# Split-precision matmuls stream their moving columns and outputs in reverse order, and two small SBUF buffers change place in the allocation order

A Trainium2 kernel in raw Bass, reviewed for correctness before it was run.

## The reference

~~~python
import jax, jax.numpy as jnp
from jax import lax
import numpy as np
D_MODEL = 1024
BATCH = 1
SEQ = 256
DEPTH = 2
CHUNK = 64
HEAD_DIM = 64
N_MIXERS = 4
HEADS_PER_GROUP = 4
GROUP_W = HEADS_PER_GROUP * HEAD_DIM
D_MIX = N_MIXERS * GROUP_W
Q_BLOCK = 128
SWA_KV_HEADS = 2
SWA_WINDOW_CHUNKS = 2
KV_W_SWA = SWA_KV_HEADS * HEAD_DIM
CHUNK_LEFT = 8
REL_CLIP = 128
ALIBI_MAX_BIAS = 8.0
D_FF_DENSE = 2816
N_EXPERTS = 8
TOP_K = 2
D_FF_EXPERT = 3584
RMS_EPS = 1e-6
COL_SIZES = (GROUP_W, GROUP_W, GROUP_W,
             GROUP_W, KV_W_SWA, KV_W_SWA,
             GROUP_W, GROUP_W, GROUP_W,
             GROUP_W, GROUP_W, GROUP_W, HEADS_PER_GROUP)
IN_COLS = sum(COL_SIZES)
kernel_name = "hybrid_chunk_causal_parallel_heads_moe"
def rms_norm(x, g):
    xf = x.astype(jnp.float32)
    y = xf * lax.rsqrt(jnp.mean(xf * xf, axis=-1, keepdims=True) + RMS_EPS)
    return (y * g.astype(jnp.float32)).astype(x.dtype)
def _split_cols(h):
    outs, off = [], 0
    for n in COL_SIZES:
        outs.append(h[..., off:off + n])
        off += n
    return outs
def _heads(t, n):
    return t.reshape(t.shape[0], t.shape[1], n, HEAD_DIM)
def _alibi_slopes(n):
    return jnp.exp2(-ALIBI_MAX_BIAS * jnp.arange(1, n + 1, dtype=jnp.float32) / n)
def _chunk_band(x, n_chunks):
    Bn, S = x.shape[0], x.shape[1]
    nC = S // CHUNK
    xc = x.reshape((Bn, nC, CHUNK) + x.shape[2:])
    pad = jnp.zeros((Bn, n_chunks - 1) + xc.shape[2:], x.dtype)
    xp = jnp.concatenate([pad, xc], axis=1)
    band = jnp.stack([xp[:, i:i + nC] for i in range(n_chunks)], axis=2)
    return band.reshape((Bn, nC, n_chunks * CHUNK) + x.shape[2:])
def _band_valid(nC, n_chunks):
    key_chunk = jnp.arange(nC)[:, None] - (n_chunks - 1) + jnp.arange(n_chunks * CHUNK)[None, :] // CHUNK
    return key_chunk >= 0
def stick_breaking_attention(q, k, v):
    Bn, S, H, d = q.shape
    nb = S // Q_BLOCK
    scale = d ** -0.5
    qb = q.reshape(Bn, nb, Q_BLOCK, H, d).transpose(1, 0, 2, 3, 4)
    s_idx = jnp.arange(S)
    def block(args):
        qi, b = args
        t_idx = b * Q_BLOCK + jnp.arange(Q_BLOCK)
        z = jnp.einsum('bqhd,bshd->bhqs', qi, k).astype(jnp.float32) * scale
        strict = s_idx[None, :] < t_idx[:, None]
        log_1m = jnp.where(strict, jax.nn.log_sigmoid(-z), 0.0)
        suffix = lax.cumsum(log_1m, axis=3, reverse=True) - log_1m
        w = jnp.where(strict, jnp.exp(jax.nn.log_sigmoid(z) + suffix), 0.0)
        return jnp.einsum('bhqs,bshd->bqhd', w.astype(v.dtype), v)
    out = lax.map(block, (qb, jnp.arange(nb)))
    return out.transpose(1, 0, 2, 3, 4).reshape(Bn, S, H, d)
def sliding_window_sink_attention(q, k, v, sinks, slopes):
    Bn, S, Hq, d = q.shape
    Hkv = k.shape[2]
    G = Hq // Hkv
    nC = S // CHUNK
    n = SWA_WINDOW_CHUNKS
    W = n * CHUNK
    qc = q.reshape(Bn, nC, CHUNK, Hkv, G, d)
    kb = _chunk_band(k, n)
    vb = _chunk_band(v, n)
    rel = (n - 1) * CHUNK + jnp.arange(CHUNK)[:, None] - jnp.arange(W)[None, :]
    alibi = (-slopes[:, None, None] * jnp.abs(rel).astype(jnp.float32)[None]).reshape(Hkv, G, CHUNK, W)
    logits = jnp.einsum('bcqhgd,bckhd->bchgqk', qc, kb).astype(jnp.float32) * (d ** -0.5) + alibi
    logits = jnp.where(_band_valid(nC, n)[None, :, None, None, None, :], logits, -jnp.inf)
    sink = jnp.broadcast_to(sinks.astype(jnp.float32).reshape(1, 1, Hkv, G, 1, 1), logits.shape[:-1] + (1,))
    p = jax.nn.softmax(jnp.concatenate([logits, sink], axis=-1), axis=-1)[..., :W]
    out = jnp.einsum('bchgqk,bckhd->bcqhgd', p.astype(v.dtype), vb)
    return out.reshape(Bn, S, Hq, d)
def chunked_relpos_attention(q, k, v, rel_table):
    Bn, S, H, d = q.shape
    nC = S // CHUNK
    n = CHUNK_LEFT + 1
    W = n * CHUNK
    qc = q.reshape(Bn, nC, CHUNK, H, d)
    kb = _chunk_band(k, n)
    vb = _chunk_band(v, n)
    rel = (n - 1) * CHUNK + jnp.arange(CHUNK)[:, None] - jnp.arange(W)[None, :]
    idx = jnp.clip(rel, -REL_CLIP, REL_CLIP) + REL_CLIP
    bias = jnp.take(rel_table, idx, axis=1).astype(jnp.float32)
    logits = jnp.einsum('bcqhd,bckhd->bchqk', qc, kb).astype(jnp.float32) * (d ** -0.5) + bias
    logits = jnp.where(_band_valid(nC, n)[None, :, None, None, :], logits, -jnp.inf)
    p = jax.nn.softmax(logits, axis=-1)
    out = jnp.einsum('bchqk,bckhd->bcqhd', p.astype(v.dtype), vb)
    return out.reshape(Bn, S, H, d)
def forgetting_attention(q, k, v, log_f):
    Bn, S, H, d = q.shape
    nb = S // Q_BLOCK
    scale = d ** -0.5
    c = lax.cumsum(log_f, axis=1).transpose(0, 2, 1)
    qb = q.reshape(Bn, nb, Q_BLOCK, H, d).transpose(1, 0, 2, 3, 4)
    cb = c.reshape(Bn, H, nb, Q_BLOCK).transpose(2, 0, 1, 3)
    s_idx = jnp.arange(S)
    def block(args):
        qi, ci, b = args
        t_idx = b * Q_BLOCK + jnp.arange(Q_BLOCK)
        logits = jnp.einsum('bqhd,bshd->bhqs', qi, k).astype(jnp.float32) * scale
        logits = logits + ci[..., None] - c[:, :, None, :]
        logits = jnp.where(s_idx[None, :] <= t_idx[:, None], logits, -jnp.inf)
        p = jax.nn.softmax(logits, axis=-1)
        return jnp.einsum('bhqs,bshd->bqhd', p.astype(v.dtype), v)
    out = lax.map(block, (qb, cb, jnp.arange(nb)))
    return out.transpose(1, 0, 2, 3, 4).reshape(Bn, S, H, d)
def swiglu(h, w_gate, w_up, w_down):
    return (jax.nn.silu(h @ w_gate) * (h @ w_up)) @ w_down
def moe_swiglu(h, w_router, w_gate, w_up, w_down):
    Bn, S, D = h.shape
    t = h.reshape(-1, D)
    logits = (t @ w_router).astype(jnp.float32)
    top_val, top_idx = lax.top_k(logits, TOP_K)
    top_w = jax.nn.softmax(top_val, axis=-1)
    gates = jnp.sum(jax.nn.one_hot(top_idx, N_EXPERTS, dtype=jnp.float32) * top_w[..., None], axis=1)
    y = jnp.zeros_like(t)
    for e in range(N_EXPERTS):
        y = y + gates[:, e:e + 1].astype(t.dtype) * swiglu(t, w_gate[e], w_up[e], w_down[e])
    return y.reshape(Bn, S, D)
def setup_inputs(seed: int = 0) -> dict:
    key = jax.random.key(seed)
    ks = jax.random.split(key, 20)
    n_dense = (DEPTH + 1) // 2
    n_moe = DEPTH // 2
    nrm = jax.random.normal
    f32 = jnp.float32
    return {
        "x": nrm(ks[0], (BATCH, SEQ, D_MODEL), f32),
        "g_mix": 1.0 + 0.02 * nrm(ks[1], (DEPTH, D_MODEL), f32),
        "w_in": nrm(ks[2], (DEPTH, D_MODEL, IN_COLS), f32) * D_MODEL ** -0.5,
        "b_f": jnp.linspace(2.0, 6.0, HEADS_PER_GROUP, dtype=f32)[None, :] + 0.1 * nrm(ks[3], (DEPTH, HEADS_PER_GROUP), f32),
        "g_q": 1.0 + 0.02 * nrm(ks[4], (DEPTH, 3, HEAD_DIM), f32),
        "g_k": 1.0 + 0.02 * nrm(ks[5], (DEPTH, 3, HEAD_DIM), f32),
        "swa_sinks": 0.5 * nrm(ks[6], (DEPTH, HEADS_PER_GROUP), f32),
        "rel_bias": 0.5 * nrm(ks[7], (DEPTH, HEADS_PER_GROUP, 2 * REL_CLIP + 1), f32),
        "g_out": 1.0 + 0.02 * nrm(ks[8], (DEPTH, N_MIXERS, GROUP_W), f32),
        "w_out": nrm(ks[9], (DEPTH, D_MIX, D_MODEL), f32) * D_MIX ** -0.5,
        "g_ffn": 1.0 + 0.02 * nrm(ks[10], (DEPTH, D_MODEL), f32),
        "w_ff_gate": nrm(ks[11], (n_dense, D_MODEL, D_FF_DENSE), f32) * D_MODEL ** -0.5,
        "w_ff_up": nrm(ks[12], (n_dense, D_MODEL, D_FF_DENSE), f32) * D_MODEL ** -0.5,
        "w_ff_down": nrm(ks[13], (n_dense, D_FF_DENSE, D_MODEL), f32) * D_FF_DENSE ** -0.5,
        "w_router": nrm(ks[14], (n_moe, D_MODEL, N_EXPERTS), f32) * D_MODEL ** -0.5,
        "w_exp_gate": nrm(ks[15], (n_moe, N_EXPERTS, D_MODEL, D_FF_EXPERT), f32) * D_MODEL ** -0.5,
        "w_exp_up": nrm(ks[16], (n_moe, N_EXPERTS, D_MODEL, D_FF_EXPERT), f32) * D_MODEL ** -0.5,
        "w_exp_down": nrm(ks[17], (n_moe, N_EXPERTS, D_FF_EXPERT, D_MODEL), f32) * D_FF_EXPERT ** -0.5,
    }
def reference(x, g_mix, w_in, b_f, g_q, g_k, swa_sinks, rel_bias, g_out, w_out, g_ffn,
              w_ff_gate, w_ff_up, w_ff_down, w_router, w_exp_gate, w_exp_up, w_exp_down):
    H = HEADS_PER_GROUP
    slopes = _alibi_slopes(H)
    for l in range(DEPTH):
        h = rms_norm(x, g_mix[l])
        qa, ka, va, qb, kb, vb, qc, kc, vc, qd, kd, vd, fd = _split_cols(h @ w_in[l])
        oa = stick_breaking_attention(_heads(qa, H), _heads(ka, H), _heads(va, H))
        ob = sliding_window_sink_attention(rms_norm(_heads(qb, H), g_q[l, 0]),
                                           rms_norm(_heads(kb, SWA_KV_HEADS), g_k[l, 0]),
                                           _heads(vb, SWA_KV_HEADS), swa_sinks[l], slopes)
        oc = chunked_relpos_attention(rms_norm(_heads(qc, H), g_q[l, 1]),
                                      rms_norm(_heads(kc, H), g_k[l, 1]),
                                      _heads(vc, H), rel_bias[l])
        log_f = jax.nn.log_sigmoid(fd.astype(jnp.float32) + b_f[l].astype(jnp.float32))
        od = forgetting_attention(rms_norm(_heads(qd, H), g_q[l, 2]),
                                  rms_norm(_heads(kd, H), g_k[l, 2]),
                                  _heads(vd, H), log_f)
        Bn, S = x.shape[0], x.shape[1]
        groups = [rms_norm(o.reshape(Bn, S, GROUP_W), g_out[l, i]) for i, o in enumerate((oa, ob, oc, od))]
        x = x + jnp.concatenate(groups, axis=-1) @ w_out[l]
        h2 = rms_norm(x, g_ffn[l])
        if l % 2 == 0:
            i = l // 2
            x = x + swiglu(h2, w_ff_gate[i], w_ff_up[i], w_ff_down[i])
        else:
            i = l // 2
            x = x + moe_swiglu(h2, w_router[i], w_exp_gate[i], w_exp_up[i], w_exp_down[i])
    return x
_drawn_inputs = setup_inputs
def setup_inputs(seed=0):
    import zlib
    import numpy as np
    out = dict(_drawn_inputs(seed))
    spreads = {}
    factors = {'g_q': 2.763, 'swa_sinks': 4.963}
    for name, (base, spread) in spreads.items():
        noise = np.random.default_rng([zlib.crc32(name.encode()), seed]).standard_normal(out[name].shape)
        drawn = base * np.exp(spread * noise) if base else spread * noise
        out[name] = __import__('jax').numpy.asarray(drawn.astype(out[name].dtype))
    for name, factor in factors.items():
        out[name] = (out[name] * factor).astype(out[name].dtype)
    return out
~~~

## The kernel before

This version passed the check below.

Parts that the change does not touch are left out, as marked.

~~~python
from contextlib import ExitStack
import numpy as np
import concourse.bass as bass
from concourse import mybir
ALU = mybir.AluOpType
ACT = mybir.ActivationFunctionType
AX = mybir.AxisListType
F32 = mybir.dt.float32
F32R = mybir.dt.float32r
I32 = mybir.dt.int32
ds = bass.ds
P = 128
T = 256
NT = T // P
D = 1024
KD = D // P
L = 2
H = 4
HD = 64
GW = H * HD
EPS = 1e-6
SCALE = HD ** -0.5
NEG = -1e30
FD = 2816
FE = 3584
E = 8
CLIP = 128
RB = 2 * CLIP + 1
EXT = 384
SC = 3 * P
ORDER = ["D", "A", "C", "B"]
COL0 = {"A": 0, "B": 768, "C": 1280, "D": 2048}
COLS = {"A": 768, "B": 512, "C": 768, "D": 772}
CAT = {"A": 0, "B": 1, "C": 2, "D": 3}
QK = {"B": 0, "C": 1, "D": 2}
YB = (6, 4)
UNIT = 4096
LINE = 128
def whole_lines(floats):
    return -(-floats // LINE) * LINE
WIN = [{}, {}]
_at = 0
# ... lines 43 to 49 left out
HANKEL = [_at, WIN[1]["A"] + KD * COLS["A"]]
SETS = [[(8, 2, 3), (0, 1, 6)], [(4, 5, 0), (2, 3, 6)]]
HIGH = [(4, 5, 7), (1, 8, 7)]
UNITS = {g: [(0, 512, 0), (0, 512, 1)] + ([] if g == "B" else [(512, COLS[g] - 512, 0), (512, COLS[g] - 512, 1)])
         for g in ORDER}
FT = 512
QUARTERS = 4
FILLS = [
# ... lines 58 to 62 left out
FILL = {name: n for n, name in enumerate(FILLS)}
NFILL = len(FILLS)
assert NFILL % 2 == 0
PROJECTIONS = [
    ("D", 0), ("D", 1), ("D", 2), ("D", 3), ("A", 0), ("A", 1), ("A", 2), ("A", 3), ("C", 0), ("C", 1), ("C", 2),
    ("B", 0), ("B", 1), ("C", 3)]
PUNIT = {unit: n for n, unit in enumerate(PROJECTIONS)}
ALL_PROJECTED = {g: max(n for (group, _), n in PUNIT.items() if group == g) for g in ORDER}
SPLIT = ["A", "C", "B"]
ALL_SPLIT = max(PUNIT[g, 1] for g in SPLIT)
NQ = 4 * len(SPLIT)
NPU = len(PUNIT)
NPF = NPU + 2
SUSE = {n: i for i, n in enumerate(["Dsum", "D", "Az", "Aw", "C", "B", "out"])}
NSU = len(SUSE)
C_ID, C_UP, C_NEGLOW = 0, 128, 128 + 257
C_AMASK = C_NEGLOW + 256
C_ANEG, C_CAUSAL, C_BLOCK = C_AMASK + SC, C_AMASK + 2 * SC, C_AMASK + 3 * SC
C_ALIBI = C_AMASK + 4 * SC
C_IOTA = C_ALIBI + H * SC
C_REV = C_IOTA + P
C_TOK = C_REV + E
C_ALL = C_TOK + NT
G_MIX, G_FFN, G_OUT, G_Q, G_K = 0, L * KD, 2 * L * KD, 3 * L * KD, 3 * L * KD + 3 * L
G_ALL = G_K + 3 * L
NORMED = {(g, u): n for n, (g, u) in enumerate((g, u) for g in ORDER if g != "A" for u in range(2))}
SOFT = [g for g in ORDER if g != "A"]
FIRST_OUT = [("D", 0), ("A", 0)]
LAST_OUT = [("B", 1), ("C", 1)]
EXPS = {"D": 0, "A": H, "C": H + 1, "B": 2 * H + 1}
NEXP = 3 * H + 1
R_MASK, R_COUNT, R_DIFF, R_ALL = (9, 19), 22, 24, 31
def shape_constants():
# ... lines 96 to 113 left out
    c[:, C_TOK:C_TOK + NT] = np.arange(P)[:, None] + P * np.arange(NT)[None]
    return c
def trunk(nc, x_in, g_mix, w_in, b_f, g_q, g_k, swa_sinks, rel_bias, g_out, w_out, g_ffn,
          w_ff_gate, w_ff_up, w_ff_down, w_router, w_exp_gate, w_exp_up, w_exp_down, consts, out):
    with ExitStack() as ctx:
        def sb(name, shape, dt=F32):
            return ctx.enter_context(nc.sbuf_tensor(name, shape, dt))
        def sem(name):
            return ctx.enter_context(nc.semaphore(name))
        def sb_both(name, shape):
            with nc.sbuf_tensor(name, shape, F32) as plain:
                pass
            return plain, ctx.enter_context(nc.sbuf_tensor(name + "_rounded", shape, F32R))
        ext = nc.dram_tensor("ext_rel_bias", [L, H, EXT], F32).ap()
        normed = nc.dram_tensor("normed_rows", [T, D], F32).ap()
        kept = nc.dram_tensor("expert_rows", [(E - 1) * P, D], F32).ap()
        with nc.sbuf_tensor("wmem", [P, 9 * UNIT], F32) as wmem:
            pass
        low_win = [{}, {}]
        for l, g in ((l, g) for l in range(L) for g in SPLIT):
            with ExitStack() as below:
                if WIN[l][g]:
                    below.enter_context(nc.sbuf_tensor(f"below_{l}_{g}", [P, WIN[l][g]], F32))
                low = below.enter_context(nc.sbuf_tensor(f"low_{l}_{g}", [P, KD * COLS[g]], F32R))
            low_win[l][g] = low[:].rearrange("p (k c) -> p k c", k=KD)
        units_r = [sb(f"unit_{u}_rounded", [P, UNIT], F32R) for u in range(9)]
        x = sb("x", [P, NT, D])
        xs = sb("xs", [P, NT, D])
        hT, hT_r = sb_both("hT", [P, KD, T])
        qkT, qkT_r = sb_both("qkT", [P, 2, 4, T])
        vbuf, vbuf_r = sb_both("vbuf", [P, 2, NT, GW])
        stage, stage_r = sb_both("stage", [P, NT, 512])
        sq = sb("sq", [P, 512])
        obuf = sb("obuf", [P, NT, GW])
        osq = sb("osq", [P, NT, GW])
        grow = osq[0:G_ALL, NT - 1, GW - P:GW]
        con = sb("con", [P, C_ALL])
        gT = sb("gT", [P, G_ALL])
        picked = sb("picked", [P, E], I32)
        spot = sb("spot", [P, 2, NT], I32)
        base = sb("base", [P, NT, E])
        chosen = sb("chosen", [P, NT, E])
        place = sb("place", [P, 2, NT])
        hit = sb("hit", [P, 2, NT])
        share = sb("share", [P, 2, NT])
        other = sb("other", [P, NT])
        bfr = sb("bfr", [P, L, H])
        sink = sb("sink", [P, L, NT, H])
        nsink = sb("nsink", [P, L, NT, H])
        wr = sb("wr", [P, KD, E])
        mhalf = sb("mhalf", [P, 8])
        ssx = sb("ssx", [P, NT])
        rx0 = sb("rx0", [P, NT])
        rx = sb("rx", [P, 2 * L, NT])
        ssq = sb("ssq", [P, 2, 8])
        rq0 = sb("rq0", [P, 2, 8])
        rq = sb("rq", [P, 2, 8])
        sso = sb("sso", [P, NT])
        ro0 = sb("ro0", [P, NT])
        ro = sb("ro", [P, NT])
        fraw = sb("fraw", [P, NT, H])
        fu = sb("fu", [P, NT, H])
        fa = sb("fa", [P, NT, H])
        fe = sb("fe", [P, NT, H])
        fl = sb("fl", [P, NT, H])
        fr = sb("fr", [P, NT, H])
        fsp = sb("fsp", [P, NT, H])
        nm = sb("nm", [P, NT * H])
        rsum = sb("rsum", [P, NT * H])
        rinv = sb("rinv", [P, NT * H])
        esink = sb("esink", [P, NT * H])
        lg2 = sb("lg2", [P, NT, E])
        tmp = sb("tmp", [P, NT, E])
        one1 = sb("one1", [P, NT, E])
# ... lines 188 to 201 left out
        ps = ctx.enter_context(nc.psum_tensor("ps", [P, 8, 512], F32))
        def scratch(l, n, size=H * SC):
            at = WIN[l]["D"] + n * H * SC
            return wmem[:, at:at + size]
        assert 4 * H * SC <= KD * COLS["D"]
        Lbufs, L2s, pTs, tabCs = [[scratch(l, n).rearrange("p (h c) -> p h c", h=H) for l in range(L)] for n in range(4)]
# ... lines 208 to 214 left out
        def all_t(a):
            return a.rearrange("p (k t) -> p k t", t=T)
        def slots(a, part):
            return a[:, part * KD * P:(part + 1) * KD * P].rearrange("p (k t) -> p k t", t=P)
        qf_r = qkT_r[:].rearrange("p a b t -> p (a b t)")
        xh_r = all_t(qf_r)
# ... lines 221 to 234 left out
        def win(l, g):
            return wmem[:, WIN[l][g]:WIN[l][g] + KD * COLS[g]].rearrange("p (k c) -> p k c", k=KD)
        high_win = {g: units_r[u][:].rearrange("p (k c) -> p k c", k=KD) for g, u in (("A", 6), ("C", 7), ("B", 6))}
        xs_high = [all_t(units_r[8][:, 0:UNIT // 2]), all_t(units_r[1][:, UNIT // 2:UNIT])]
        xs_low = [all_t(units_r[8][:, UNIT // 2:UNIT]), all_t(units_r[5][:, UNIT // 2:UNIT])]
        def unit(u, k=KD, cols=FT):
            return wmem[:, u * UNIT:u * UNIT + k * cols].rearrange("p (k c) -> p k c", k=k)
        wo = wmem[:, 6 * UNIT:8 * UNIT].rearrange("p (k c) -> p k c", k=KD)
        s_x = [sem(f"x_{t}_loaded") for t in range(NT)]
# ... lines 244 to 337 left out
        def bank(name):
            return ps[:, 6 + FILL[name] % 2, :]
        def pbank(m):
            return ps[:, m % 2, :]
        DENSE_STEPS = FD // FT + 1
        EXPERT_STEPS = FE // FT
        assert FD == (DENSE_STEPS - 1) * FT + FT // 2 and DENSE_STEPS % 2 == 0 and EXPERT_STEPS % 2 == 1
        MOE_STEPS = E * EXPERT_STEPS
        def steps(eng, one, n, first, use, parity):
            peeled = n if n == DENSE_STEPS else n - 4
            for s in range(peeled):
                one(s, (parity + s) % 2, first + s, use + (parity + s) // 2, None)
            if peeled == n:
                return
            with eng.Fori(0, 2) as i:
                for s in (peeled, peeled + 1):
                    one(s, (parity + s) % 2, eng.snap(i * 2 + (first + s)), eng.snap(i + (use + (parity + s) // 2)), i)
        def pairs(eng, body):
            with eng.Fori(0, E // 2) as pair:
# ... lines 357 to 366 left out
        def unless_last(eng, s, n, loop, run):
            if loop is None:
                if s < n - 1:
                    run()
                return
            if s < n - 3:
                run()
                return
            with eng.If(loop < 1):
                run()
            eng.end_ifs()
        def next_expert(eng, pair, p, run):
            if p == 0:
                run()
                return
            with eng.If(pair < E // 2 - 1):
                run()
            eng.end_ifs()
        def hidden_cols(s, dense):
            return FT // 2 if dense and s == 1 else FT
        def weight(u, kind, cols):
            k, c = (KD, cols) if kind < 2 else (cols // P, D)
            return units_r[u][:, 0:k * c].rearrange("p (k c) -> p k c", k=k)
        def quarter_r(u, q, cols):
            n = KD * cols // QUARTERS
            return units_r[u][:, q * n:(q + 1) * n]
        def quarter(u, q, cols):
            n = KD * cols // QUARTERS
            return wmem[:, u * UNIT + q * n:u * UNIT + (q + 1) * n]
        def scale_qk(eng, l, gi, g, t):
            filled(eng, l, (g, "qk", t))
# ... lines 398 to 411 left out
        def table_rows(l):
            return bass.AP(tensor=ext.tensor, offset=ext.offset + l * H * EXT, ap=[[1, P], [EXT, H], [1, T]])
        block = ctx.enter_context(nc.Block())
        @block.sync
        def _(sp):
# ... lines 417 to 439 left out
            def twice(rows):
                return bass.AP(tensor=rows.tensor, offset=rows.offset, ap=[[HD, 3 * L], [0, 2], [1, HD]])
            load_x(0)
            sp.dma_start(con[:, 0:P], consts[:, 0:P]).then_inc(s_id, 16)
# ... lines 444 to 464 left out
            def first_steps(l, gate, up, down, second):
                cols = FT
                first, second_ = ((gate, 0), (up, 1)) if l else ((up, 1), (gate, 0))
                sp.wait_ge(pr_full, l * NPF + ALL_PROJECTED["A"] + 1)
                load_up(first[0], l, 0, first[1], 0, cols)
                sp.wait_ge(pr_full, l * NPF + PUNIT["C", 1] + 1)
                load_w_out(l, 1)
# ... lines 472 to 509 left out
                        continue
                    e, s = divmod(n, EXPERT_STEPS)
                    step_ = DENSE_STEPS + n
                    sp.wait_ge((g_full, u_full, d_full)[kind], step_ * 2 - 2)
                    if kind < 2:
                        load_up((w_exp_gate, w_exp_up)[kind][0, e], 1, n % 2, kind, s * FT)
                    else:
                        load_down(w_exp_down[0, e], 1, n % 2, s * FT)
            for n, (half, t) in enumerate((half, t) for half in range(2) for t in range(NT)):
                sp.wait_ge(x_added, 4 * E + n + 1)
                cols = slice(half * 512, (half + 1) * 512)
                sp.dma_start(out[0, t * P:(t + 1) * P, cols], x[:, t, cols]).then_inc(s_out, 16)
            sp.wait_ge(s_out, 16 * 2 * NT)
        @block.tensor
        def _(pe):
            ident = con[:, C_ID:C_ID + P]
            up = con[:, C_UP:C_UP + 257]
            neglow = con[:, C_NEGLOW:C_NEGLOW + 256]
            def open_fill(l, name):
                n = FILL[name]
                if n >= 2:
                    pe.wait_ge(tr_free[n % 2], l * (NFILL // 2) + n // 2)
            def norm(l, name, parts=range(4)):
                for i in parts:
                    t, half = i // 2, i % 2
                    if name == "x" and l == 0:
                        pe.wait_ge(s_x[t], 16)
                    elif name == "x":
                        pe.wait_ge(x_added, i + 1)
                    elif t == 0:
                        pe.wait_ge(pr_free[half], (l + 1) * (NPF // 2))
                    else:
                        pe.wait_ge(sc_free, (l + 1) * NSU)
                    open_fill(l, (name, i))
                    for b in range(4):
                        k = 4 * half + b
                        mm = pe.transpose(bank((name, i))[:, b * P:(b + 1) * P], x[:, t, k * P:(k + 1) * P], ident)
                    mm.then_inc(tr_full, 1)
            def project(l, g, u, halves=(0, 1)):
# ... lines 549 to 553 left out
                    if m >= 2:
                        pe.wait_ge(pr_free[m % 2], l * (NPF // 2) + m // 2)
                    if u == 0:
                        pe.wait_ge(s_win[g], 16 * (l + 1))
                    if u == 2 and g == "D":
                        pe.wait_ge(s_wd[1], 16 * (l + 1))
                    if g in SPLIT and u < 2:
                        pe.wait_ge(hx_low, NT * l + t + 1)
                for half in halves:
                    if half and m < NT:
                        emptied(pe, l, ("x", 2 * m + 1))
                    if half and u == 0 and g == "D":
                        pe.wait_ge(s_wd[0], 16 * (l + 1))
                    for k in range(4 * half, 4 * half + 4):
                        if g in SPLIT and u < 2:
                            if k % 2 == 0:
                                pe.wait_ge(w_low, NQ * l + 4 * SPLIT.index(g) + k // 2 + 1)
                            xh, xl = [part[l][:, k, t * P:(t + 1) * P] for part in (xs_high, xs_low)]
                            pe.matmul(pbank(m)[:, 0:cols], xh, high_win[g][:, k, :], start=(k == 0), stop=False)
                            pe.matmul(pbank(m)[:, 0:cols], xh, low_win[l][g][:, k, 0:cols], start=False, stop=False)
                            mm = pe.matmul(pbank(m)[:, 0:cols], xl, high_win[g][:, k, :], start=False, stop=(k == KD - 1))
                            continue
                        mm = pe.matmul(pbank(m)[:, 0:cols], hT[:, k, t * P:(t + 1) * P], win(l, g)[:, k, c0:c0 + cols],
                                       start=(k == 0), stop=(k == KD - 1))
                if 1 in halves:
                    mm.then_inc(pr_full, 1)
            def qk_transposes(l, g, t):
                nb = 3 if g == "B" else 4
                m = PUNIT[g, t]
                open_fill(l, (g, "qk", t))
                pe.wait_ge(pr_free[m % 2], l * (NPF // 2) + m // 2 + 1)
                for b in range(nb):
                    mm = pe.transpose(bank((g, "qk", t))[:, b * P:(b + 1) * P], stage[:, t, b * P:(b + 1) * P], ident)
                mm.then_inc(tr_full, 1)
            def q_k(gi, g, h):
                if g == "B":
                    qb, lo = h % 2, HD * (h // 2)
                    kb = 2
                else:
                    qb, kb, lo = h // 2, 2 + h // 2, HD * (h % 2)
                return qkT[lo:lo + HD, gi % 2, qb, :], qkT[lo:lo + HD, gi % 2, kb, :]
            def wait_scores_free(l, use):
                n = SUSE[use]
                if n:
                    pe.wait_ge(sc_free, l * NSU + n)
            def forget_sums(l):
# ... lines 600 to 603 left out
                for h in range(H):
                    pe.matmul(ps[:, 2 + h, 0:T], spbs[l][:, h, :], up[:, 1:1 + T], start=True, stop=False)
                    mm = pe.matmul(ps[:, 2 + h, P:T], spbs[l][:, H + h, :], up[:, 1:1 + P], start=False, stop=True)
                mm.then_inc(sc_full, 1)
            def scores(l, g):
# ... lines 609 to 612 left out
                for h in range(H):
                    q, k = q_k(gi, g, h)
                    if g == "A":
                        pe.matmul(ps[:, 2 + h, 0:T], k[:, 0:P], q[:, 0:T], start=True, stop=True, skip_group_check=True)
                        mm = pe.matmul(ps[:, 2 + h, T:SC], k[:, P:T], q[:, P:T], start=False, stop=True,
                                       skip_group_check=True)
                    else:
                        pe.matmul(ps[:, 2 + h, 0:P], q[:, 0:P], k[:, 0:P], start=True, stop=True)
                        mm = pe.matmul(ps[:, 2 + h, P:SC], q[:, P:T], k[:, 0:T], start=True, stop=True)
                mm.then_inc(sc_full, 1)
            def stick_sums(l):
                pe.wait_ge(a_sp, 2 * (l + 1))
                pe.wait_ge(sc_free, l * NSU + SUSE["Aw"])
                for h in range(H):
                    o, sp_ = ps[:, 2 + h, :], L2s[l][:, h, :]
                    pe.matmul(o[:, 0:T], neglow[:, P:2 * P], sp_[:, 0:T], start=False, stop=True, skip_group_check=True)
                    pe.matmul(o[:, P:T], neglow[:, 0:P], sp_[:, T:SC], start=False, stop=True, skip_group_check=True)
                    mm = pe.matmul(o[:, T:SC], neglow[:, P:2 * P], sp_[:, T:SC], start=False, stop=True,
                                   skip_group_check=True)
                mm.then_inc(sc_full, 1)
            def p_transposes(l, g, h):
# ... lines 634 to 638 left out
            def values(l, g):
# ... lines 640 to 652 left out
                for h in range(H):
# ... lines 654 to 656 left out
                    pe.matmul(o[0], w[:, h, 0:P], v[0], start=True, stop=True)
                    pe.matmul(o[1], w[:, h, P:2 * P], v[0], start=True, stop=False)
                    mm = pe.matmul(o[1], w[:, h, 2 * P:SC], v[1], start=False, stop=True)
                mm.then_inc(tr_full, 1)
            def o_transposes(l, g):
# ... lines 662 to 668 left out
            def out_project(l, t, g, kk):
                first, last = (g, kk) == FIRST_OUT[t], (g, kk) == LAST_OUT[t]
                if kk == 0:
                    pe.wait_ge(s_wo[CAT[g] // 2], 16 * (l + 1))
                if first:
                    if t == 0:
                        for b in range(2):
# ... lines 676 to 680 left out
                for half in range(2):
                    mm = pe.matmul(ps[:, 2 * t + half, :], oT[:, t, k * P:(k + 1) * P], wo[:, k, half * 512:(half + 1) * 512],
                                   start=first, stop=last)
                    if last and t == 0:
                        mm.then_inc(pr_full, 1)
# ... lines 686 to 779 left out
                out_project(l, 1, "C", 1)
                if l == 0:
                    emptied(pe, l, ("y", 0))
                    emptied(pe, l, ("y", 1))
            def second_norm(l):
                norm(l, "y", (2, 3))
            def second_ready(l):
                emptied(pe, l, ("y", 2))
                emptied(pe, l, ("y", 3))
            def gate_up(l, i, step, bufs, src, t, cols, count, kinds=(0, 1)):
                for kind in kinds:
                    full = (g_full, u_full)[kind]
                    hi, lo = weight(HIGH[l][kind], kind, cols), weight(SETS[l][i][kind], kind, cols)
                    o = ps[:, 2 * bufs + kind, 0:cols]
                    for k in range(KD):
                        if t == 0 and k % 2 == 0:
                            pe.wait_ge(lo_ready[kind], step * QUARTERS + (k // 2 + 1))
                        xhk, xlk = src[0][:, k, t * P:(t + 1) * P], src[1][:, k, t * P:(t + 1) * P]
                        pe.matmul(o, xhk, hi[:, k, :], start=(k == 0), stop=False)
                        pe.matmul(o, xhk, lo[:, k, :], start=False, stop=False)
                        mm = pe.matmul(o, xlk, hi[:, k, :], start=False, stop=(k == KD - 1))
                    mm.then_inc(full, count)
            def transposes(bufs, cols, done, count):
                pe.wait_ge(h_ready, done)
                for b in range(cols // P):
                    mm = pe.transpose(ps[:, 2 * bufs, b * P:(b + 1) * P], hid[bufs][:, b * P:(b + 1) * P], ident)
                mm.then_inc(t_full, count)
            def down(l, i, step, bufs, t, cols, done, count, first=False, part_of=None):
                hi, lo = weight(HIGH[l][2], 2, cols), weight(SETS[l][i][2], 2, cols)
                pe.wait_ge(hl_ready, done)
                blocks = cols // P
                for b in part_of or range(blocks):
                    hhb, hlb = [a[:, bufs, b * P:(b + 1) * P] for a in (hh_r, hl_r)]
                    for half in range(2):
                        part = b * QUARTERS // blocks + (half if blocks < QUARTERS else 0)
                        if t == 0 and (half == 0 or blocks < QUARTERS):
                            pe.wait_ge(lo_ready[2], step * QUARTERS + (part + 1))
                        o, c = ps[:, YB[t] + half, :], slice(half * 512, (half + 1) * 512)
                        pe.matmul(o, hhb, hi[:, b, c], start=(first and b == 0), stop=False, skip_group_check=True)
                        pe.matmul(o, hhb, lo[:, b, c], start=False, stop=False, skip_group_check=True)
                        mm = pe.matmul(o, hlb, hi[:, b, c], start=False, stop=(b == blocks - 1), skip_group_check=True)
                if not part_of or blocks - 1 in part_of:
                    mm.then_inc(d_full, count)
            def all_tokens(l, n, first_step, use, parity):
                src = (xh_r, hT_r)
                def one(s, i, step, use_, _):
                    cols = hidden_cols(s, l == 0)
                    if l == 0 and s == 0:
                        gate_up(l, i, step, 0, src, 0, cols, 1, (0,))
                        second_norm(l)
                        gate_up(l, i, step, 0, src, 0, cols, 1, (1,))
                        second_ready(l)
                        gate_up(l, i, step, 1, src, 1, cols, 1, (0,))
                        transposes(0, cols, step * 2 + 1, 1)
                        gate_up(l, i, step, 1, src, 1, cols, 1, (1,))
                        down(l, i, step, 0, 0, cols, step * 2 + 1, 1, first=True)
                        transposes(1, cols, step * 2 + 2, 1)
                        return
                    gate_up(l, i, step, 0, src, 0, cols, 1)
                    if s:
                        down(l, 1 - i, step - 1, 1, 1, hidden_cols(s - 1, l == 0), step * 2, 1, first=(s == 1))
                    transposes(0, cols, step * 2 + 1, 1)
                    gate_up(l, i, step, 1, src, 1, cols, 1)
                    if l == 0 and s == n - 1:
# ... lines 844 to 848 left out
                        down(l, i, step, 1, 1, cols, step * 2 + 2, 1, part_of=(2, 3))
                        return
                    down(l, i, step, 0, 0, cols, step * 2 + 1, 1, first=(s == 0))
                    transposes(1, cols, step * 2 + 2, 1)
                steps(pe, one, n, first_step, use, parity)
# ... lines 854 to 865 left out
            def first_gather(half, t):
                pe.wait_ge(xs_ready, t + 1)
                pe.wait_ge(sel_first, t + 1)
                for b in range(4):
                    mm = pe.matmul(ps[:, 4 + half, b * P:(b + 1) * P], xs[:, t, (4 * half + b) * P:(4 * half + b + 1) * P],
                                   sel[:, t, :], start=(t == 0 and b == 0), stop=(t == NT - 1), skip_group_check=True)
                if t == NT - 1:
                    mm.then_inc(gx_full, 1)
            pe.wait_ge(r_dve, R_MASK[0])
            pe.matmul(order[0], up[:, 1:P + 1], mask[:, 0, :], start=True, stop=True)
            pe.matmul(ps[:, 0, 8 * E:10 * E].rearrange("p (a e) -> p a e", e=E), every,
                      mask[:, 0:1, :].broadcast_to([P, 2, E]), start=True, stop=False, skip_group_check=True).then_inc(r_pe, 1)
            second_norm(1)
            first_gather(0, 0)
# ... lines 880 to 883 left out
            pe.wait_ge(r_dve, R_MASK[1])
            pe.matmul(order[1], up[:, 1:P + 1], mask[:, 1, :], start=False, stop=True, skip_group_check=True)
            pe.matmul(total, every, mask[:, 1, :], start=False, stop=True, skip_group_check=True).then_inc(r_pe, 1)
            keep_busy(3)
            first_gather(0, 1)
# ... lines 889 to 901 left out
                    mm.then_inc(gx_full, 1)
            def back_transposes(e):
                pe.wait_ge(gx_dve, e * KD + KD)
                for t in range(NT):
                    mm = pe.transpose(ps[:, 4, t * P:(t + 1) * P], selg[:, t, :], ident)
                mm.then_inc(back_full, 1)
            def half_up(m, kind):
                e, s = divmod(m, EXPERT_STEPS)
                hi, lo = weight(HIGH[1][kind], kind, FT), weight(SETS[1][m % 2][kind], kind, FT)
                o = ps[:, 2 * (m % 2) + kind, :]
                if kind == 0 and s == 0 and e:
                    pe.wait_ge(gx_dve, e * KD + KD)
                for k in range(KD):
                    if kind == 0 and m == 0:
                        pe.wait_ge(gx_dve, k + 1)
                    if k % 2 == 0:
                        pe.wait_ge(lo_ready[kind], (DENSE_STEPS + m) * QUARTERS + k // 2 + 1)
                    xhk, xlk = xeh_r[e % 2][:, k, :], xel_r[e % 2][:, k, :]
                    pe.matmul(o, xhk, hi[:, k, :], start=(k == 0), stop=False)
                    pe.matmul(o, xhk, lo[:, k, :], start=False, stop=False)
                    mm = pe.matmul(o, xlk, hi[:, k, :], start=False, stop=(k == KD - 1))
                mm.then_inc((g_full, u_full)[kind], 2)
            def last_down():
                m = MOE_STEPS - 1
                bufs, step = m % 2, DENSE_STEPS + m
                hi, lo = weight(HIGH[1][0], 2, FT), weight(SETS[1][bufs][2], 2, FT)
                pe.wait_ge(hl_ready, step * 2 + 2)
                for half in range(2):
                    for b in range(4):
                        if not half:
                            pe.wait_ge(lo_ready[2], step * QUARTERS + b + 1)
                        hhb, hlb = [a[:, bufs, b * P:(b + 1) * P] for a in (hh_r, hl_r)]
                        o, c = ps[:, YB[0] + half, :], slice(half * 512, (half + 1) * 512)
                        pe.matmul(o, hhb, hi[:, b, c], start=False, stop=False, skip_group_check=True)
                        pe.matmul(o, hhb, lo[:, b, c], start=False, stop=False, skip_group_check=True)
                        mm = pe.matmul(o, hlb, hi[:, b, c], start=False, stop=(b == 3), skip_group_check=True)
                    mm.then_inc(out_full, 1)
            def scatter():
                for half, ready, banks in ((0, ye_dve, 4), (1, ye_act, 0)):
                    pe.wait_ge(ready, E)
                    if not half:
                        pe.wait_ge(gx_back, 1)
                    for t in range(NT):
                        pe.matmul(ps[:, banks + t, :], back[:, t * P:(t + 1) * P], ye[:, half * 512:(half + 1) * 512],
                                  start=True, stop=True).then_inc(e_full, 1)
            def slot_down(m, part_of=None):
                e, s = divmod(m, EXPERT_STEPS)
                step = DENSE_STEPS + m
                if s == 0 and e:
                    pe.wait_ge(ye_dve, e)
                    pe.wait_ge(ye_act, e)
                if m == 0:
                    pe.wait_ge(x_added, 4)
                down(1, m % 2, step, m % 2, 0, FT, step * 2 + 2, 2, first=(s == 0), part_of=part_of)
            def slots_path():
                for m in range(MOE_STEPS):
# ... lines 958 to 987 left out
        def _(act):
# ... lines 989 to 1011 left out
            def read_values(l, g, u):
# ... lines 1013 to 1017 left out
                if g == "D":
                    act.activation(fraw[:, u - 2, :], pbank(m)[:, GW:GW + H], ACT.Copy, scale=scale)
                act.activation(vbuf[:, gi % 2, u - 2, :], pbank(m)[:, 0:GW], ACT.Copy, scale=scale).then_inc(pr_free[m % 2], 1)
            def square_unit(l, g, u):
                m = PUNIT[g, u]
# ... lines 1023 to 1027 left out
                if g == "D":
                    act.wait_ge(rx_ready, NT * 2 * l + u + 1)
                act.activation(sq[:, 0:cols], pbank(m)[:, 0:cols], ACT.Square, scale=rx[:, 2 * l, u:u + 1]).then_inc(sq_ready, 1)
            def x_high(l, t):
                emptied(act, l, ("x", 2 * t))
# ... lines 1033 to 1035 left out
            def w_in_high(l, g, q):
# ... lines 1037 to 1040 left out
                ks = slice(2 * q, 2 * q + 2)
                act.activation(high_win[g][:, ks, :], win(l, g)[:, ks, 0:FT], ACT.Copy).then_inc(w_high, 1)
            def forget(l):
                act.wait_ge(f_dve, 3 * l + 1)
# ... lines 1045 to 1088 left out
            def attention(l):
# ... lines 1090 to 1162 left out
                else:
# ... lines 1164 to 1166 left out
                    norm_read(l, "y", 3)
            def high(l, i, kind, step, use, cols=FT, first=False, last=False):
                act.wait_ge(s_raw[i][kind], (use + 1) * 16)
                if last:
                    act.wait_ge(g_full, step * 2 + 2)
                elif not first:
                    act.wait_ge((g_full, u_full, d_full)[kind], step * 2)
                for q in range(QUARTERS):
                    act.activation(quarter_r(HIGH[l][0 if last else kind], q, cols), quarter(SETS[l][i][kind], q, cols),
                                   ACT.Copy).then_inc(hi_ready[kind], 1)
            def first_high(l, kind):
                act.wait_ge(pr_full, l * NPF + max(ALL_PROJECTED["B"], ALL_PROJECTED["C"]) + 1)
                act.wait_ge(s_tabm, l + 1)
                high(l, 0, kind, l * DENSE_STEPS, l * (DENSE_STEPS // 2), hidden_cols(0, l == 0), first=True)
            def silu(bufs, done, count, cols, scale=1.0):
                act.wait_ge(g_full, done)
# ... lines 1183 to 1186 left out
            def all_tokens(l, n, first_step, use, parity):
                def one(s, i, step, use_, loop):
                    cols = hidden_cols(s, l == 0)
                    act.wait_ge(rx_ready, NT * (2 * l + 2))
                    silu(0, step * 2 + 1, 1, cols, rx[:, 2 * l + 1, 0:1])
                    high(l, i, 2, step, use_, cols, first=(s == 0 and l == 0))
                    hidden_high(0, step * 2 + 1, 1, cols)
                    after = hidden_cols(s + 1, l == 0)
# ... lines 1195 to 1257 left out
        def _(pool):
# ... lines 1259 to 1274 left out
            def unit_rstd(l, g, u):
                n = NORMED[g, u] + l * len(NORMED)
                k = 6 if g == "B" else 8
                pool.wait_ge(ssq_ready, n + 1)
                rstd(rq0[:, u, 0:k], ssq[:, u, 0:k], 1.0 / HD, rq[:, u, 0:k], rq_part, rq_ready, n + 1)
            def group_rstd(l, gi):
                n = 4 * l + gi
# ... lines 1282 to 1348 left out
        def _(dve):
# ... lines 1350 to 1352 left out
            def norm_read(l, name, parts):
                c0 = (G_FFN if name == "y" else G_MIX) + l * KD
                if name == "y" and l == 0:
                    for i in parts:
# ... lines 1357 to 1364 left out
                        ins.then_inc(tr_free[i % 2], 1)
                    return
                for i in parts:
                    t = i // 2
# ... lines 1369 to 1371 left out
            def spread(ap, n, width):
                return ap.unsqueeze(2).broadcast_to([P, n, width])
            def other_gains():
                dve.wait_ge(gains_T, 2)
# ... lines 1376 to 1383 left out
            def w_in_low(l, g, q):
                dve.wait_ge(w_high, NQ * l + 4 * SPLIT.index(g) + q + 1)
                ks = slice(2 * q, 2 * q + 2)
                dve.tensor_tensor(low_win[l][g][:, ks, 0:FT], win(l, g)[:, ks, 0:FT], high_win[g][:, ks, :], ALU.subtract) \
                    .then_inc(w_low, 1)
            def copy_unit(l, u):
                m = PUNIT["A", u]
                dve.wait_ge(pr_full, l * NPF + m + 1)
                filled(dve, l, ("D", "qk", u))
                dve.tensor_scalar(stage[:, u, :], pbank(m)[:, :], rx[:, 2 * l, u:u + 1], None, ALU.mult).then_inc(pr_free[m % 2], 1)
            def sum_squares(l, g, u):
                n = NORMED[g, u] + l * len(NORMED)
                k = 6 if g == "B" else 8
                dve.wait_ge(sq_ready, n + 1)
                dve.tensor_reduce(ssq[:, u, 0:k], sq[:, 0:k * HD].rearrange("p (h c) -> p h c", c=HD), AX.X, ALU.add) \
                    .then_inc(ssq_ready, 1)
            def scale_unit(l, g, u):
# ... lines 1401 to 1618 left out
            def stick_logits(l):
# ... lines 1620 to 1622 left out
                dve.wait_ge(sc_free, l * NSU + SUSE["Aw"] + 1)
            def low(l, i, kind, step, cols=FT, last=False):
                for q in range(QUARTERS):
                    dve.wait_ge(hi_ready[kind], step * QUARTERS + (q + 1))
# ... lines 1627 to 1832 left out
_INS = ["x", "g_mix", "w_in", "b_f", "g_q", "g_k", "swa_sinks", "rel_bias", "g_out", "w_out", "g_ffn",
        "w_ff_gate", "w_ff_up", "w_ff_down", "w_router", "w_exp_gate", "w_exp_up", "w_exp_down"]
_OUTS = [((1, 256, 1024), "float32")]
def kernel(**inputs):
# ... lines 1837 to 1844 left out
    for name, value in given.items():
        a = _np.ascontiguousarray(value)
        arrays[f"in_{name}_dram"] = a
        args.append(nc.dram_tensor(f"in_{name}_dram", a.shape, _mybir.dt.from_np(a.dtype), kind="ExternalInput").ap())
    for i, (shape, dtype) in enumerate(_OUTS):
        dt = _mybir.dt.from_np(_np.dtype(dtype))
        args.append(nc.dram_tensor(f"out_{i}_dram", shape, dt, kind="ExternalOutput").ap())
# ... lines 1852 to 1856 left out
~~~

## The change

The three-term float32r products (high by high, high by low, low by high) in the input projections, dense FFN and experts go through a helper, `from_last`. It walks the moving operand and the PSUM output from the last column to the first, so each product still lands in its own column. The buffers `ssq` and `rq0` now sit after `hT` and after `qkT`. This shifts `qkT` by 64 bytes per partition relative to `hT` and leaves later large buffers such as `vbuf` at their old phase modulo 128 bytes.

~~~diff
--- before.py
+++ after.py
@@ -139,9 +139,11 @@
         units_r = [sb(f"unit_{u}_rounded", [P, UNIT], F32R) for u in range(9)]
         x = sb("x", [P, NT, D])
         xs = sb("xs", [P, NT, D])
         hT, hT_r = sb_both("hT", [P, KD, T])
+        ssq = sb("ssq", [P, 2, 8])
         qkT, qkT_r = sb_both("qkT", [P, 2, 4, T])
+        rq0 = sb("rq0", [P, 2, 8])
         vbuf, vbuf_r = sb_both("vbuf", [P, 2, NT, GW])
         stage, stage_r = sb_both("stage", [P, NT, 512])
         sq = sb("sq", [P, 512])
         obuf = sb("obuf", [P, NT, GW])
@@ -164,10 +166,8 @@
         mhalf = sb("mhalf", [P, 8])
         ssx = sb("ssx", [P, NT])
         rx0 = sb("rx0", [P, NT])
         rx = sb("rx", [P, 2 * L, NT])
-        ssq = sb("ssq", [P, 2, 8])
-        rq0 = sb("rq0", [P, 2, 8])
         rq = sb("rq", [P, 2, 8])
         sso = sb("sso", [P, NT])
         ro0 = sb("ro0", [P, NT])
         ro = sb("ro", [P, NT])
@@ -524,8 +524,10 @@
         def _(pe):
             ident = con[:, C_ID:C_ID + P]
             up = con[:, C_UP:C_UP + 257]
             neglow = con[:, C_NEGLOW:C_NEGLOW + 256]
+            def from_last(out, stationary, moving, start, stop, **kw):
+                return pe.matmul(out[:, ::-1], stationary, moving[:, ::-1], start=start, stop=stop, **kw)
             def open_fill(l, name):
                 n = FILL[name]
                 if n >= 2:
                     pe.wait_ge(tr_free[n % 2], l * (NFILL // 2) + n // 2)
@@ -568,11 +570,11 @@
                         if g in SPLIT and u < 2:
                             if k % 2 == 0:
                                 pe.wait_ge(w_low, NQ * l + 4 * SPLIT.index(g) + k // 2 + 1)
                             xh, xl = [part[l][:, k, t * P:(t + 1) * P] for part in (xs_high, xs_low)]
-                            pe.matmul(pbank(m)[:, 0:cols], xh, high_win[g][:, k, :], start=(k == 0), stop=False)
-                            pe.matmul(pbank(m)[:, 0:cols], xh, low_win[l][g][:, k, 0:cols], start=False, stop=False)
-                            mm = pe.matmul(pbank(m)[:, 0:cols], xl, high_win[g][:, k, :], start=False, stop=(k == KD - 1))
+                            from_last(pbank(m)[:, 0:cols], xh, high_win[g][:, k, :], start=(k == 0), stop=False)
+                            from_last(pbank(m)[:, 0:cols], xh, low_win[l][g][:, k, 0:cols], start=False, stop=False)
+                            mm = from_last(pbank(m)[:, 0:cols], xl, high_win[g][:, k, :], start=False, stop=(k == KD - 1))
                             continue
                         mm = pe.matmul(pbank(m)[:, 0:cols], hT[:, k, t * P:(t + 1) * P], win(l, g)[:, k, c0:c0 + cols],
                                        start=(k == 0), stop=(k == KD - 1))
                 if 1 in halves:
@@ -794,11 +796,11 @@
                     for k in range(KD):
                         if t == 0 and k % 2 == 0:
                             pe.wait_ge(lo_ready[kind], step * QUARTERS + (k // 2 + 1))
                         xhk, xlk = src[0][:, k, t * P:(t + 1) * P], src[1][:, k, t * P:(t + 1) * P]
-                        pe.matmul(o, xhk, hi[:, k, :], start=(k == 0), stop=False)
-                        pe.matmul(o, xhk, lo[:, k, :], start=False, stop=False)
-                        mm = pe.matmul(o, xlk, hi[:, k, :], start=False, stop=(k == KD - 1))
+                        from_last(o, xhk, hi[:, k, :], start=(k == 0), stop=False)
+                        from_last(o, xhk, lo[:, k, :], start=False, stop=False)
+                        mm = from_last(o, xlk, hi[:, k, :], start=False, stop=(k == KD - 1))
                     mm.then_inc(full, count)
             def transposes(bufs, cols, done, count):
                 pe.wait_ge(h_ready, done)
                 for b in range(cols // P):
@@ -814,11 +816,11 @@
                         part = b * QUARTERS // blocks + (half if blocks < QUARTERS else 0)
                         if t == 0 and (half == 0 or blocks < QUARTERS):
                             pe.wait_ge(lo_ready[2], step * QUARTERS + (part + 1))
                         o, c = ps[:, YB[t] + half, :], slice(half * 512, (half + 1) * 512)
-                        pe.matmul(o, hhb, hi[:, b, c], start=(first and b == 0), stop=False, skip_group_check=True)
-                        pe.matmul(o, hhb, lo[:, b, c], start=False, stop=False, skip_group_check=True)
-                        mm = pe.matmul(o, hlb, hi[:, b, c], start=False, stop=(b == blocks - 1), skip_group_check=True)
+                        from_last(o, hhb, hi[:, b, c], start=(first and b == 0), stop=False, skip_group_check=True)
+                        from_last(o, hhb, lo[:, b, c], start=False, stop=False, skip_group_check=True)
+                        mm = from_last(o, hlb, hi[:, b, c], start=False, stop=(b == blocks - 1), skip_group_check=True)
                 if not part_of or blocks - 1 in part_of:
                     mm.then_inc(d_full, count)
             def all_tokens(l, n, first_step, use, parity):
                 src = (xh_r, hT_r)
@@ -916,11 +918,11 @@
                         pe.wait_ge(gx_dve, k + 1)
                     if k % 2 == 0:
                         pe.wait_ge(lo_ready[kind], (DENSE_STEPS + m) * QUARTERS + k // 2 + 1)
                     xhk, xlk = xeh_r[e % 2][:, k, :], xel_r[e % 2][:, k, :]
-                    pe.matmul(o, xhk, hi[:, k, :], start=(k == 0), stop=False)
-                    pe.matmul(o, xhk, lo[:, k, :], start=False, stop=False)
-                    mm = pe.matmul(o, xlk, hi[:, k, :], start=False, stop=(k == KD - 1))
+                    from_last(o, xhk, hi[:, k, :], start=(k == 0), stop=False)
+                    from_last(o, xhk, lo[:, k, :], start=False, stop=False)
+                    mm = from_last(o, xlk, hi[:, k, :], start=False, stop=(k == KD - 1))
                 mm.then_inc((g_full, u_full)[kind], 2)
             def last_down():
                 m = MOE_STEPS - 1
                 bufs, step = m % 2, DENSE_STEPS + m
@@ -931,11 +933,11 @@
                         if not half:
                             pe.wait_ge(lo_ready[2], step * QUARTERS + b + 1)
                         hhb, hlb = [a[:, bufs, b * P:(b + 1) * P] for a in (hh_r, hl_r)]
                         o, c = ps[:, YB[0] + half, :], slice(half * 512, (half + 1) * 512)
-                        pe.matmul(o, hhb, hi[:, b, c], start=False, stop=False, skip_group_check=True)
-                        pe.matmul(o, hhb, lo[:, b, c], start=False, stop=False, skip_group_check=True)
-                        mm = pe.matmul(o, hlb, hi[:, b, c], start=False, stop=(b == 3), skip_group_check=True)
+                        from_last(o, hhb, hi[:, b, c], start=False, stop=False, skip_group_check=True)
+                        from_last(o, hhb, lo[:, b, c], start=False, stop=False, skip_group_check=True)
+                        mm = from_last(o, hlb, hi[:, b, c], start=False, stop=(b == 3), skip_group_check=True)
                     mm.then_inc(out_full, 1)
             def scatter():
                 for half, ready, banks in ((0, ye_dve, 4), (1, ye_act, 0)):
                     pe.wait_ge(ready, E)
~~~

## The check

The check is the build for the chip, then a run in the instruction-level simulator with its race detector on. The run must end, and the outputs must be finite and agree with the reference within bounds. The ways it can end:

A. it passes
B. a data race: two accesses to the same memory (SBUF, PSUM or DRAM) that nothing orders, a PSUM bank conflict among them
C. a semaphore race: a wait that different increments can meet, or an increment or clear that is not ordered with a wait and can change what the wait sees
D. deadlock or hang: instructions wait on each other for ever, whether the build finds the cycle, the simulator stops, or the run times out
E. NaN or inf turns up in an output or on the way
F. wrong values: finite, but they differ from the reference by more than the check allows
G. a read of memory that was never written or still holds another tile's data, or an access out of bounds
H. the build refuses the kernel: no space, an operand or instruction that the hardware rules do not allow, or a check of the builder such as low-precision accumulation
I. the chip stops the program with an error

## The review, before the run

**Column mapping.** `from_last` calls `pe.matmul(out[:, ::-1], stationary, moving[:, ::-1], ...)`. Both views reverse the same free dimension. Step j reads moving column N-1-j and writes output column N-1-j, so out[:, c] is still stationary.T @ moving[:, c]. The stationary operand is not reversed, so rows are unchanged.

**Shapes.** Each reversed operand is two-dimensional after integer indexing: `pbank(m)[:, 0:cols]`, `high_win[g][:, k, :]`, `low_win[l][g][:, k, 0:cols]`, `hi[:, b, c]`, `ps[:, YB[t] + half, :]`.
- Projections with `u < 2` have cols = 512 and `high_win` is 512 wide.
- `gate_up` uses 512, or 256 at the short dense step, on both sides.
- `down` uses 512.

Lengths match, counts are even, and no output exceeds one bank.

**Accumulation.** All three terms of every group are converted, in `project`, `gate_up`, `down`, `half_up` and `last_down`. Even a mix would be correct, since direction does not decide which column receives which sum. The Trainium skill's PSUM page says a start matmul clears the whole 2 KiB bank on the written quadrants. The reversed start address (column 511 or 255) is in the same bank as column 0, so the zero region is unchanged. All columns are written by the start matmul, so later terms add. `last_down` continues sums opened by `down(..., first=(s == 0))`, and both cover full banks. Each column adds its terms in the same order as before.

**Semaphores.** `from_last` returns the instruction. `mm = from_last(...)` remains the last matmul before each `mm.then_inc(...)`: `pr_full`, `g_full`, `u_full`, `d_full`, `out_full`. The number of increments, their counts and all waits are untouched. Consumers wait for the final matmul, so no reader sees a partly written bank because of direction. Producers release weights by k chunk or quarter (`lo_ready`, `w_low`). A reversed read stays inside the same k row or the same b and half. In `down` with four blocks, part = b covers the whole row b; with two blocks, part = 2b + half covers that half row. The waits still cover every byte read.

**Scope.** The helper is defined inside the tensor block before its nested users, and `skip_group_check` passes through `**kw`.

**SBUF layout.** `ssq` and `rq0` are 2·8·4 = 64 bytes per partition each. `qkT` moves up by 64 bytes and `vbuf` through `rx` by 128. After the old place of `rq0`, later buffers are back where they were, so total space is unchanged under 32- or 64-byte rounding. `sb_both` frees the plain tensor and at once reallocates the rounded one. Neither new allocation comes between those two steps, so the aliases still coincide. `wmem`, `low_win` and `units_r` all lie before the moved buffers. The visible views of `qkT` (`qf_r`, `xh_r`) are built from the tensor, not from a neighbour's address. An offset of 64 bytes meets the element alignment rule for float32r.

**`ssq` and `rq0` traffic.** Writers, readers and the semaphores `ssq_ready` and `rq_ready` are the same. The buffers no longer sit among the small statistics, but they overlap nothing.

**Least trust.** The negative step itself: the slice `::-1` has to yield offset N-1 and step -1, and the matmul checks have to accept that for a float32r moving operand and a PSUM output. The Trainium skill's TensorE page allows negative column steps for fast weight load, which shows that signed steps exist in the encoding. It does not state the rule for a float32r moving operand or output. The Hankel load `ap=[[1, P], [EXT, H], [1, T]]` yields p + t, while the relative bias needs p - k. Some reversed read probably exists already, though the lines are not shown. Nothing shown forbids the form. If it were refused, the failure would come at build.

Chances: A 0.69, B 0.03, C 0.01, D 0.01, E 0.01, F 0.04, G 0.03, H 0.16, I 0.02.

Forecast: A

## The result

The version passed the check. It also gave the right result on a Trainium2 chip.

## Which parts matter

Each of these was run through the same check:

- the change without its part at lines 798 to 800 (from `pe.matmul(o, xhk, hi[:, k, :], start=(k == 0), stop=False)`) of the kernel before: passed the check
- the change without its part at lines 920 to 937 (from `pe.matmul(o, xhk, hi[:, k, :], start=(k == 0), stop=False)`) of the kernel before: passed the check

## Why

**Both sides turn together.** `from_last` issues `pe.matmul(out[:, ::-1], stationary, moving[:, ::-1], ...)`. Step j reads moving column N-1-j and writes output column N-1-j, so every product keeps its column, and the stationary rows do not move. Reversing only one side would have mirrored the columns, with finite wrong values. The views are sliced before they are reversed, as in `from_last(pbank(m)[:, 0:cols], ...)` and `o = ps[:, 2 * bufs + kind, 0:cols]`. With a 256-column step the reversed walk therefore covers 255 down to 0. Reversing the full bank first and then slicing would have written 511 down to 256 instead.

**Accumulation.** The opening matmul writes every column of the view, and the later terms add to the same columns. The reversed start, column 511 or 255, is in the same 2 KiB bank as column 0, so what the start flag clears is unchanged. Each column still receives its three terms in the same order for each k or b.

**Mixed directions.** Two runs with a part left out bear on this. Without the `gate_up` part, forward and reversed groups work side by side in different sums. Without the part at lines 920 to 937, `half_up` and `last_down` walk forward while `down` stays reversed. `last_down` has `start=False` throughout and writes `ps[:, YB[0] + half, :]`, the banks that `down` opens with `start=(first and b == 0)`. That version therefore adds forward terms onto sums opened in reverse, and it passed. Direction does not decide which column a term reaches. Neither part is needed for correctness.

**Weights still being prepared.** One matmul reads its whole moving operand after its wait, so a wait that covered only the front of a row would be wrong in either direction; reversal would read the unreleased columns first. In `gate_up` the wait `lo_ready[kind], step * QUARTERS + (k // 2 + 1)` releases a quarter of 2 * cols floats, which is two whole k rows. In `down` with four blocks a quarter is 1024 floats, one whole row b, and `part` is b. With two blocks a quarter is 512 floats, one half row, and `part` is 2b + half. In `project`, `w_low` counts pairs of k, matching `ks = slice(2 * q, 2 * q + 2)`. Every reversed read stays inside the released piece. Quarters cut across columns, under the same waits, would have left part of a row unreleased in either direction.

**Completion.** The helper returns the instruction, so `mm.then_inc(pr_full, 1)`, `mm.then_inc(full, count)`, `mm.then_inc(d_full, count)` and `mm.then_inc(out_full, 1)` still hang on the last matmul. Without the `return`, `mm` would be None and the build would have stopped there.

**SBUF order.** `ssq` and `rq0` take 2 * 8 * 4 = 64 bytes per partition each. They stand between whole `sb_both` calls, so each plain tensor and its `_rounded` twin still get the same address. An allocation slipped between the two halves of one pair would have parted the twins. The printed views placed by offset in `wmem` and `units_r` keep their places, because those tensors come before the moved buffers. `qf_r` and `xh_r` are views of `qkT_r` and move with it.

**What is not settled.** No run isolates the projection part, the `down` part or the move of the two buffers. They are shown safe only as parts of the whole, together with the reasoning above. Whether the reversal or the 64-byte shift alters the running time is not shown.

## On a chip

A simulator pass leaves open whether the silicon walks a moving operand and a PSUM output with step -1 as the simulator does. The Trainium skill's TensorE page states a range of negative column steps only for weights loaded by fast weight load. Here the reported Trainium2 run gave the right result, which answers the question of values for this kernel as it was run; speed rests on nothing shown.

## The review in hindsight

The forecast was right. The deciding step was "Both views reverse the same free dimension", joined with the check that `lo_ready` and `w_low` release whole rows or whole half rows, so that reading from the far end meets no unfinished bytes. The claim "Even a mix would be correct" was borne out by the run that left `half_up` and `last_down` walking forward.

The largest doubt, H at 0.16, was whether the build accepts a negative step for a float32r moving operand and a PSUM output. No printed line closed it; the run did. One support offered there was thin: "Some reversed read probably exists already" was drawn from the Hankel load. A table indexed by p + t does need a reversal along one axis to give a difference, but no printed line shows which instruction makes it, so that step proved nothing about matmul operands.

## What to carry to other kernels

When a change reverses the walk of a matmul, check that the moving operand and the output are reversed over the same sliced range, and that the stationary operand is left alone. Then check every partial-release wait: it must cover every byte that the matmul behind it reads, in either direction, and a reversed walk reads the last column first. When small buffers move in an allocation list, look for pairs that rely on taking the same address and confirm that nothing was placed inside a pair.
